# A change to a kernel

A Trainium2 kernel in Tile. Each change is traced through the code before it is run; then its result is given, and at the end why.

## The inputs

From the reference program:

~~~python
D_MODEL = 2048
BATCH = 1
SEQ = 256
DEPTH = 1
DEC_BATCH = 8
DEC_SEQ = 1
PAST_LEN = 1024
PAGE_SIZE = 128
MEM_LEN = 256
CHUNK = 128
G_GROUPS = 8
G_WIDTH = 768
G_GDIM = G_WIDTH // G_GROUPS
SWA_HEADS = 12
SWA_KV = 4
SWA_HD = 64
SWA_WIDTH = SWA_HEADS * SWA_HD
SWA_KV_WIDTH = SWA_KV * SWA_HD
WINDOW = 128
QBLOCK = 128
MEM_HEADS = 4
MEM_HD = 128
MEM_WIDTH = MEM_HEADS * MEM_HD
N_BRANCH = 3
D_FF = 5632
CONV_W = 3
EPS = 1e-6
N_IN = 2 * G_WIDTH + SWA_WIDTH + 2 * SWA_KV_WIDTH + MEM_WIDTH + N_BRANCH * D_MODEL
kernel_name = 'hybrid_gmlp_swa_mem_convffn_step'
_drawn_inputs = setup_inputs
def setup_inputs(seed: int = 0) -> dict:
    key = jax.random.key(seed)
    ks = jax.random.split(key, 32)
    def nrm(k, shape, scale):
        return jax.random.normal(k, shape, jnp.float32) * scale
    win_buf = min(WINDOW, PAST_LEN)
    return {
        'x_prompt': nrm(ks[0], (BATCH, SEQ, D_MODEL), 1.0),
        'x_sample': nrm(ks[1], (DEC_BATCH, DEC_SEQ, D_MODEL), 1.0),
        'cache_swa_k': nrm(ks[2], (DEPTH, DEC_BATCH, win_buf, SWA_KV, SWA_HD), 1.0),
        'cache_swa_v': nrm(ks[3], (DEPTH, DEC_BATCH, win_buf, SWA_KV, SWA_HD), 1.0),
        'cache_mem_k': nrm(ks[4], (DEPTH, DEC_BATCH, MEM_LEN, MEM_HEADS, MEM_HD), 1.0),
        'cache_mem_v': nrm(ks[5], (DEPTH, DEC_BATCH, MEM_LEN, MEM_HEADS, MEM_HD), 1.0),
        'state_conv': nrm(ks[6], (DEPTH, DEC_BATCH, CONV_W - 1, 2 * D_FF), 1.0),
        'mem_prompt': nrm(ks[7], (BATCH, MEM_LEN, D_MODEL), 1.0),
        'norm_mix_g': 1.0 + nrm(ks[8], (DEPTH, D_MODEL), 0.02),
        'w_in': nrm(ks[9], (DEPTH, D_MODEL, N_IN), D_MODEL ** -0.5),
        'gmlp_norm_g': 1.0 + nrm(ks[10], (DEPTH, G_WIDTH), 0.02),
        'gmlp_ws': nrm(ks[11], (DEPTH, G_GROUPS, CHUNK, CHUNK), 0.5 * CHUNK ** -0.5),
        'gmlp_bs': 1.0 + nrm(ks[12], (DEPTH, G_GROUPS, CHUNK), 0.02),
        'attn_sinks': nrm(ks[13], (DEPTH, SWA_HEADS), 0.5),
        'mem_norm_g': 1.0 + nrm(ks[14], (DEPTH, D_MODEL), 0.02),
        'w_mem_kv': nrm(ks[15], (DEPTH, D_MODEL, 2 * MEM_WIDTH), D_MODEL ** -0.5),
        'w_br_g': nrm(ks[16], (DEPTH, G_WIDTH, D_MODEL), G_WIDTH ** -0.5),
        'w_br_a': nrm(ks[17], (DEPTH, SWA_WIDTH, D_MODEL), SWA_WIDTH ** -0.5),
        'w_br_m': nrm(ks[18], (DEPTH, MEM_WIDTH, D_MODEL), MEM_WIDTH ** -0.5),
        'w_out': nrm(ks[19], (DEPTH, D_MODEL, D_MODEL), D_MODEL ** -0.5),
        'norm_ffn_g': 1.0 + nrm(ks[20], (DEPTH, D_MODEL), 0.02),
        'w_up': nrm(ks[21], (DEPTH, D_MODEL, 2 * D_FF), D_MODEL ** -0.5),
        'conv_w': nrm(ks[22], (DEPTH, CONV_W, 2 * D_FF), CONV_W ** -0.5),
        'conv_b': nrm(ks[23], (DEPTH, 2 * D_FF), 0.02),
        'w_down': nrm(ks[24], (DEPTH, D_FF, D_MODEL), D_FF ** -0.5),
        'final_norm_g': 1.0 + nrm(ks[25], (D_MODEL,), 0.02),
    }
def setup_inputs(seed=0):
    import zlib
    import numpy as np
    out = dict(_drawn_inputs(seed))
    spreads = {}
    factors = {'norm_mix_g': 2.766,
     'gmlp_norm_g': 21.27,
     'gmlp_bs': 21.907,
     'attn_sinks': 49.456,
     'mem_norm_g': 21.352,
     'norm_ffn_g': 8.039,
     'conv_b': 10.993,
     'final_norm_g': 20.107,
     'cache_mem_k': 5.028,
     'cache_mem_v': 4.705}
    for name, (base, spread) in spreads.items():
        noise = np.random.default_rng([zlib.crc32(name.encode()), seed]).standard_normal(out[name].shape)
        drawn = base * np.exp(spread * noise) if base else spread * noise
        out[name] = jnp.asarray(drawn.astype(out[name].dtype))
    for name, factor in factors.items():
        out[name] = (out[name] * factor).astype(out[name].dtype)
    return out
~~~

## The kernel

This version passes the check below. Parts that the changes do not touch are left out, as marked.

~~~python
import math
from contextlib import ExitStack
import concourse.bass as bass
import concourse.tile as tile
from concourse import mybir
from concourse.masks import make_identity
from concourse._compat import with_exitstack
F32 = mybir.dt.float32
F32R = mybir.dt.float32r
BF16 = mybir.dt.bfloat16
AF = mybir.ActivationFunctionType
ALU = mybir.AluOpType
AX = mybir.AxisListType
PSUM = bass.MemoryType.PSUM
D = 2048
NP = 256
NS = 8
NT = NP + NS
KB = D // 128
FF = 5632
FB = FF // 128
EPS = 1e-6
QS = 64 ** -0.5
# ... lines 24 to 30 left out
class InOrder:
    def __init__(self, tc, eng):
        self.tc, self.eng, self.prev = tc, eng, None
    def __getattr__(self, name):
        f = getattr(self.eng, name)
        def call(*a, **k):
            r = f(*a, **k)
            if self.prev is not None:
                self.tc.add_manual_dep(r.ins, self.prev.ins.name,
                                       mybir.DependencyInfo(mybir.DependencyClass.NoSync,
                                                            mybir.DependencyReason.DATA), reason="order")
            self.prev = r
            return r
        return call
@with_exitstack
def body(ctx, tc, x_prompt, x_sample, cache_swa_k, cache_swa_v, cache_mem_k, cache_mem_v, state_conv,
         mem_prompt, norm_mix_g, w_in, gmlp_norm_g, gmlp_ws, gmlp_bs, attn_sinks, mem_norm_g, w_mem_kv,
         w_br_g, w_br_a, w_br_m, w_out, norm_ffn_g, w_up, conv_w, conv_b, w_down, final_norm_g,
         slope_col,
         y_prompt, y_sample, o_kp, o_vp, o_ks, o_vs, o_mk, o_mv, o_gp, o_gs, o_cp, o_cs):
    nc = tc.nc
    V, S, T, Y, G = (InOrder(tc, e) for e in (nc.vector, nc.scalar, nc.tensor, nc.sync, nc.gpsimd))
    add_, mul_, sub_ = ALU.add, ALU.mult, ALU.subtract
    cst = ctx.enter_context(tc.tile_pool(name="cst", bufs=1))
    res = ctx.enter_context(tc.tile_pool(name="res", bufs=1))
# ... lines 56 to 66 stand in the diff
        assert slot > clock[0], (slot, clock[0])
        TL.setdefault(slot, []).append(fn)
    def later(n, fn):
        at(clock[0] + n, fn)
    def pump():
        clock[0] += 1
        for fn in TL.pop(clock[0], ()):
            fn()
# ... lines 75 to 128 stand in the diff
    gT = cst.tile([128, 64], F32, name="gT")
    cvT = cst.tile([128, 4, 88], F32, name="cvT")
    r_bc = cst.tile([128, NT], F32, name="r_bc")
# ... lines 132 to 195 stand in the diff
        V.tensor_copy(gT[:, 16:64], tp[:, 0:48])
# ... lines 197 to 203 stand in the diff
        los = [wp.tile([128, 512], F32R, name="wlo", tag="wlo", bufs=6) for _ in range(2)]
        vs = []
        for j in range(2):
            v = (raw[:, j, :n], his[j][:, :n], los[j][:, :n])
            if pairs:
                v = (v[0].rearrange("p (h i d) -> p h i d", h=2, i=3),) + tuple(
                    x.rearrange("p (i h d) -> p h i d", h=2, i=3) for x in v[1:])
            vs.append(v)
        for r, h, l in vs:
# ... lines 213 to 218 stand in the diff
        ws, nxt, pos = {}, 0, 0
        for i, (sp, fn) in enumerate(items):
# ... lines 221 to 252 stand in the diff
                    for j in range(2):
                        kb = 2 * kc + j
                        hi, lo = blk(ws[j][0], m), blk(ws[j][1], m)
                        T.matmul(o, lhsT=hi, rhs=ahi[:, kb, :], start=kb == 0, stop=False)
                        T.matmul(o, lhsT=hi, rhs=alo[:, kb, :], start=False, stop=False)
# ... lines 258 to 265 stand in the diff
            items.append(((lambda raw, kc=kc: load(raw, kc), 128 * nm, pairs), chunk(kc)))
    def wload(w, c0, n, r0=0):
        def load(raw, kc):
            a = r0 + 256 * kc
            Y.dma_start(raw[:, :, :n], w[a:a + 256, c0:c0 + n].rearrange("(j p) n -> p j n", p=128))
        return load
    def r_evac(name, b0, f=None):
        def evac(m, ps):
            if f is None:
                V.tensor_tensor(R[name][:, b0 + m, :], ps, r_bc, op=mul_)
            else:
                V.scalar_tensor_tensor(out=R[name][:, b0 + m, :], in0=ps, scalar=f, in1=r_bc, op0=mul_, op1=mul_)
        return evac
    win = w_in[0]
    def xab():
        return xhi, xlo
    def f6(name, dt=F32):
        R[name] = R["mix"].tile([128, 6, NT], dt, name=name, tag="f6", bufs=5)
        return R[name]
# ... lines 285 to 319 stand in the diff
        if i < 4:
            ml = M["ml", i] = R["me"].tile([128, 2, 512], F32, name="ml", tag="ml", bufs=2)
            Y.dma_start(ml, mem_prompt[0, :, 512 * i:512 * i + 512].rearrange("(t p) f -> p t f", p=128))
    def mem_prep(kc):
        me = R["me"]
        ml = M["ml", kc // 2][:, :, 256 * (kc % 2):256 * (kc % 2) + 256]
        tp = mis_t("mtp")
        for j in range(2):
            for tb in range(2):
                c = 256 * j + 128 * tb
                T.transpose(out=tp[:, c:c + 128], in_=ml[:, tb, 128 * j:128 * j + 128], identity=ident)
        mhi = me.tile([128, 2, 256], F32R, name="mhi", bufs=2)
        mlo = me.tile([128, 2, 256], F32R, name="mlo", bufs=2)
        g = [gT[:, 16 + 2 * kc + j:17 + 2 * kc + j] for j in range(2)]
        for j in range(2):
            S.activation(mhi[:, j, :], tp[:, 256 * j:256 * j + 256], AF.Copy, scale=g[j])
        for j in range(2):
            V.scalar_tensor_tensor(out=mlo[:, j, :], in0=tp[:, 256 * j:256 * j + 256], scalar=g[j], in1=mhi[:, j, :],
                                   op0=mul_, op1=sub_)
        junk = me.tile([128, 256], BF16, name="junk", bufs=1)
        for tb in range(2):
            S.activation(junk, ml[:, tb, :], AF.Square, accum_out=ssm[:, tb, kc:kc + 1])
        M[kc] = (mhi, mlo)
        if kc % 2:
            later(13, lambda: mem_load(kc // 2 + 2))
    def pre_m(kc):
        if kc == 0:
            f4("qmT")
            R["me"] = st_me.enter_context(tc.tile_pool(name="me", bufs=1, side="right"))
# ... lines 349 to 352 left out
    gemm(wload(win, 2816, 512), KB, 4, xab, r_evac("qmT", 0, MS), pre=pre_m)
    def mem_norm():
        vm = sm.tile([128, 2], F32, name="vm", bufs=1)
        def a():
            V.reduce_sum(vm, ssm, axis=AX.X)
            V.tensor_scalar(vm, vm, 1.0 / D, EPS, op0=mul_, op1=add_)
            M["n"] = inv_sqrt(rmm, vm, [128, 2])
            M["n"][0]()
        later(3, a)
        later(6, lambda: M["n"][1]())
    def mem_out(c):
        for tb in range(2):
            tr = slice(128 * tb, 128 * tb + 128)
            a = M["acc"][2 * c + tb]
            if c == 0:
                t = M["mk", tb] = R["me"].tile([128, 512], F32, name="mk", tag="ml", bufs=2)
            else:
                t = R["mv_tm"][:, tb, :]
            if tb == 0:
                V.tensor_scalar(t, a, rmm[:, tb:tb + 1], None, op0=mul_)
            else:
                S.activation(t, a, AF.Copy, scale=rmm[:, tb:tb + 1])
            M["o", c, tb] = ((o_mk, o_mv)[c][0, 0, tr].rearrange("t h d -> t (h d)"), t)
        def st():
            for tb in range(2):
                G.dma_start(*M["o", c, tb])
        later(3, st)
    def mk_trans(tb):
        tp = mis_t("mktp")
        mk = M["mk", tb]
        for h in range(4):
            T.transpose(out=tp[:, 128 * h:128 * h + 128], in_=mk[:, 128 * h:128 * h + 128], identity=ident)
        later(2, lambda: S.copy(R["mkT"][:, :, 128 * tb:128 * tb + 128], tp.rearrange("p (h t) -> p h t", h=4)))
    def mem_chunk(kc, c):
        def mm(ws):
            if kc == 0 and c == 0:
                M["acc"] = [acc_t("macc") for _ in range(4)]
            if c == 0 and kc < 7:
                mem_prep(kc + 1)
                if kc == 6:
                    mem_norm()
            mhi, mlo = M[kc]
            for j in range(2):
                hi, lo = ws[j]
                first, last = kc == 0 and j == 0, kc == 7 and j == 1
                for tb in range(2):
                    a = slice(128 * tb, 128 * tb + 128)
                    o = M["acc"][2 * c + tb]
                    T.matmul(o, lhsT=mhi[:, j, a], rhs=hi, start=first, stop=False)
                    T.matmul(o, lhsT=mhi[:, j, a], rhs=lo, start=False, stop=False)
                    T.matmul(o, lhsT=mlo[:, j, a], rhs=hi, start=False, stop=last)
                    if last and tb == 1:
                        mem_out(c)
                    pump()
        return mm
    for kc in range(8):
        for c in range(2):
            items.append(((lambda raw, kc=kc, c=c: wload(w_mem_kv[0], 512 * c, 512)(raw, kc), 512, False),
                          mem_chunk(kc, c)))
    def after_mem():
        f6("uT")
        f6("vT")
    act(after_mem)
    for c in range(2):
        gemm(wload(win, 384 * c, 384), KB, 3, xab, r_evac("uT", 3 * c))
    for c in range(2):
        gemm(wload(win, 768 + 384 * c, 384), KB, 3, xab, r_evac("vT", 3 * c))
    def plan():
        b0 = clock[0]
        def p(slot, fn, *a):
            at(b0 + slot, (lambda: fn(*a)) if a else fn)
        f6("oa_hi", F32R)
        f6("oa_lo", F32R)
# ... lines 426 to 432 left out
    def mem_closed():
        st_me.close()
        f4("om_hi", F32R)
        f4("om_lo", F32R)
    def conv_plan(p, b):
        sv = state_conv[0].rearrange("b r (n q i) -> q (b r) n i", q=4, i=32)
        st = {}
        def opening():
            s5 = st["p"] = st_s5.enter_context(tc.tile_pool(name="s5", bufs=1))
            st["crow"] = []
            for c in range(4):
                crow = s5.tile([88, 128], F32, name="crow", bufs=4)
                Y.dma_start(crow, (conv_w[0, c] if c < 3 else conv_b[0]).rearrange("(k p) -> k p", p=128))
                st["crow"].append(crow)
            for c in range(2):
                load(c)
        def load(c):
# ... lines 450 to 457 left out
        def rows(c, k):
# ... lines 459 to 480 left out
    def swa_plan(p, b):
        st, A, B = {}, {}, {}
# ... lines 483 to 503 left out
        def kv_tokens():
            kvT = R["kvT"]
# ... lines 506 to 532 left out
        def scores(t):
            q, half, i = heads[t]
            qT, kvT = R["qT"], R["kvT"]
# ... lines 536 to 539 left out
        def biased(t):
# ... lines 541 to 545 left out
            nm = A["nm", t] = sm.tile([128, 2], F32, name="nm")
# ... lines 547 to 549 left out
        def expd(t):
            q, half, i = heads[t]
            h = 6 * q + 3 * half + i
            s, nm = A["s", t], A.pop(("nm", t))
# ... lines 554 to 615 left out
        def load(n, src, b):
# ... lines 617 to 626 left out
            V.tensor_copy(KT[:, :, 128:129], R["kvT"][:, 0:2, 256 + b:257 + b])
# ... lines 628 to 633 left out
        def s_bias(k):
            sS = B["sS", k] = st["s"].tile([128, 129], F32, name="sS", tag="sS", bufs=2)
            V.scalar_tensor_tensor(out=sS, in0=st["Ds"], scalar=st["slc"], in1=B["ps"][:, 0:129], op0=mul_, op1=add_)
            nm = B["nm", k] = sm.tile([128, 1], F32, name="nm1")
            V.reduce_max(nm, sS, axis=AX.X)
            V.tensor_scalar(nm, nm, st["sinkc"], -1.0, op0=ALU.max, op1=mul_)
        def s_exp(k):
            sS, nm = B["sS", k], B["nm", k]
# ... lines 642 to 712 left out
    def mem_plan(p):
        A, st = {}, {}
# ... lines 715 to 721 left out
        def q_store():
            qs = st["k"].tile([8, 512], F32, name="qs")
# ... lines 724 to 744 left out
        def s_max():
            nm = A["nm"] = sm.tile([32, 1], F32, name="nm3", bufs=1)
# ... lines 747 to 755 left out
        def s_back():
            tp = A["st2"] = mis_t("stt2")
            for jb in range(2):
                T.transpose(out=tp[:, 32 * jb:32 * jb + 32], in_=A["pS"][:, 128 * jb:128 * jb + 128],
                            identity=ident[:32, :32])
# ... lines 761 to 809 left out
        def maxed(h):
            nm = A["nm", h] = sm.tile([128, 2], F32, name="nm2", bufs=2)
            V.reduce_max(nm, A["ps", h].rearrange("p (a b) -> p a b", a=2), axis=AX.X)
            V.tensor_scalar(nm, nm, -1.0, None, op0=mul_)
        def expd(h):
            p_ = A["p", h] = st["v"].tile([128, 2, 256], F32, name="p_", tag="p_", bufs=2)
            den = A["d", h] = sm.tile([128, 2], F32, name="den2", bufs=2)
            ps, nm = A.pop(("ps", h)), A["nm", h]
# ... lines 818 to 871 left out
    def gmlp_plan(p, b):
        st, A = {}, {}
# ... lines 874 to 907 left out
        def rows(tb):
            return (128, st["vg"][:, tb, :]) if tb < 2 else (8, st["vs"])
        def v_trans(tb, i):
            n, _ = rows(tb)
            tp = A["v", tb, i] = mis_t("vgtp")
            for k in range(4 - 2 * i):
                T.transpose(out=tp[:n, 128 * k:128 * k + 128], in_=R["vT"][:, 4 * i + k, 128 * tb:128 * tb + n],
                            identity=ident)
# ... lines 916 to 933 left out
        def mix(gp):
# ... lines 935 to 946 left out
        def m_trans(bp):
            tp = A["t", bp] = mis_t("mtp_")
            for k in range(2):
                for tb in range(2):
                    f = 128 * (2 * bp + k)
                    T.transpose(out=tp[:, 256 * k + 128 * tb:256 * k + 128 * tb + 128], in_=st["vg"][:, tb, f:f + 128],
                                identity=ident)
# ... lines 954 to 956 left out
        def s_mix():
            v = st["vs"].rearrange("p (g c) -> p g c", g=8)
            V.tensor_tensor(v, v, st["w00"].unsqueeze(2).to_broadcast([8, 8, 96]), op=mul_)
            V.tensor_tensor(v, v, st["b00"].unsqueeze(2).to_broadcast([8, 8, 96]), op=add_)
        def s_trans():
            tp = A["s"] = mis_t("astp")
            for k in range(6):
                T.transpose(out=tp[:, 8 * k:8 * k + 8], in_=st["vs"][:, 128 * k:128 * k + 128], identity=ident[:8, :8])
        def s_mul():
            V.tensor_tensor(R["uT"][:, :, 256:264], A.pop("s")[:, 0:48].rearrange("p (b t) -> p b t", b=6),
                            R["uT"][:, :, 256:264], op=mul_)
            f6("og_hi", F32R)
            f6("og_lo", F32R)
        def o_hi(i):
            k = slice(2 * i, 2 * i + 2)
            S.copy(R["og_hi"][:, k, :], R["uT"][:, k, :])
        def o_lo(i):
            k = slice(2 * i, 2 * i + 2)
            V.tensor_tensor(R["og_lo"][:, k, :], R["uT"][:, k, :], R["og_hi"][:, k, :], op=sub_)
# ... lines 976 to 985 left out
        for tb in range(3):
# ... lines 987 to 992 left out
        for tb in range(3):
            p(b + 29 + 2 * tb, v_norm, tb)
        p(b + 34, v_store)
        for gp in range(4):
            p(b + 36 + 2 * gp, mix, gp)
# ... lines 998 to 1007 left out
        p(b + 61, st_s1.close)
    def gates(gi):
        for br in range(3):
            def pre(kc, br=br):
                if kc == 0:
                    R["gt", gi, br] = R["gtp%d" % (gi % 2)].tile([128, 4, NT], F32, name="gt", tag="gt")
            def evac(m, ps, br=br):
                gt = R["gt", gi, br]
                V.tensor_tensor(gt[:, m, :], ps, r_bc, op=mul_)
                if m % 2:
                    later(2, lambda: S.activation(gt[:, m - 1:m + 1, :], gt[:, m - 1:m + 1, :], AF.Sigmoid))
            gemm(wload(win, 3328 + D * br + 512 * gi, 512), KB, 4, xab, evac, pre=pre)
    def wload_a(c0):
        def load(raw, kc):
            for j in range(2):
                q, i = (2 * kc + j) // 3, (2 * kc + j) % 3
                for half in range(2):
                    a = 64 * (6 * q + 3 * half + i)
                    Y.dma_start(raw[64 * half:64 * half + 64, j, :], w_br_a[0, a:a + 64, c0:c0 + 512])
        return load
    def open_gt():
        R["gtp1"] = st_gt.enter_context(tc.tile_pool(name="gtp1", bufs=3, side="right"))
    def open_merge():
        drain()
        st_pb.close()
        mg = st_mg.enter_context(tc.tile_pool(name="mg", bufs=1))
        R["m"] = (mg.tile([128, KB, NT], F32R, name="mghi"), mg.tile([128, KB, NT], F32R, name="mglo"))
# ... lines 1035 to 1038 left out
    def branch(gi):
        c0 = 512 * gi
        for br, (ld_, nk, nm) in enumerate(((wload(w_br_g[0], c0, 512), 6, "og"), (wload_a(c0), 6, "oa"),
                                            (wload(w_br_m[0], c0, 512), 4, "om"))):
            def evac(m, ps, br=br):
                g0, gt = R["gt", gi, 0], R["gt", gi, br]
                V.tensor_tensor(gt[:, m, :], ps, gt[:, m, :], op=mul_)
                if br:
                    later(2, lambda: V.tensor_tensor(g0[:, m, :], g0[:, m, :], gt[:, m, :], op=add_))
                if br == 2:
                    hi, lo = (x[:, 4 * gi + m, :] for x in R["m"])
                    later(3, lambda: S.copy(hi, g0[:, m, :]))
                    later(5, lambda: V.tensor_tensor(lo, g0[:, m, :], hi, op=sub_))
            gemm(ld_, nk, 4, lambda nm=nm: (R[nm + "_hi"], R[nm + "_lo"]), evac)
# ... lines 1053 to 1058 left out
    def square(kb):
        if kb == 0:
            S.activation(ssum, xT[:, kb, :], AF.Square)
            return ssum
        sq = sm.tile([128, NT], F32, name="sq", tag="sq", bufs=4)
        S.activation(sq, xT[:, kb, :], AF.Square)
        return sq
    def open_xg():
        R["xg"] = (res.tile([128, KB, NT], F32R, name="xg_hi", tag="xhi"),
                   res.tile([128, KB, NT], F32R, name="xg_lo", tag="xlo"))
    act(open_xg)
    def out_evac(gi):
        def evac(m, ps):
            kb = 4 * gi + m
            x = xT[:, kb, :]
            hi, lo = (t[:, kb, :] for t in R["xg"])
            g = gT[:, 32 + kb:33 + kb]
            V.tensor_tensor(x, ps, x, op=add_)
            def one():
                S.activation(hi, x, AF.Copy, scale=g)
                sq = square(kb)
                if kb:
                    later(2, lambda: G.tensor_tensor(ssum, ssum, sq, op=add_))
                later(2, lambda: V.scalar_tensor_tensor(out=lo, in0=x, scalar=g, in1=hi, op0=mul_, op1=sub_))
            later(1, one)
        return evac
# ... lines 1085 to 1094 stand in the diff
        st_mix.close()
        ff = R["ff"] = ctx.enter_context(tc.tile_pool(name="ff", bufs=1))
        R["a"] = (ff.tile([128, 24, NT], F32R, name="ahi"), ff.tile([128, 24, NT], F32R, name="alo"))
        R["C"] = [ff.tile([128, 4, 32], F32, name="C%d" % i) for i in range(2)]
        R["CT"] = ff.tile([128, 88, 32], F32, name="CT")
        for c in R["C"]:
            G.memset(c, 0.0)
    act(open_ff)
    def taps(n0, ab, st, a0):
        H, t = st["H", ab], st[ab]
        def bias(m):
            n = n0 + m
            S.activation(t[:, m, :], H[:, m, 2:], AF.Identity, scale=cvT[:, 2, n:n + 1], bias=cvT[:, 3, n:n + 1])
        def tap(m, i):
            n = n0 + m
            V.scalar_tensor_tensor(out=t[:, m, 0:256], in0=H[:, m, i:256 + i], scalar=cvT[:, i, n:n + 1],
                                   in1=t[:, m, 0:256], op0=mul_, op1=add_)
        def rows():
            V.tensor_tensor(t[:, :, 256:264], t[:, :, 256:264], P8[:, n0:n0 + 4, :], op=add_)
            G.tensor_copy(R["C"][ab][:, :, 0:10], H[:, :, 256:266])
        def turn():
            V.transpose(R["CT"][:, n0:n0 + 4, :].rearrange("p n i -> p (n i)"),
                        R["C"][ab].rearrange("p n i -> p (n i)"))
        for m in range(4):
            later(1 + 4 * m, lambda m=m: bias(m))
            later(3 + 4 * m, lambda m=m: tap(m, 1))
            later(5 + 4 * m, lambda m=m: tap(m, 0))
        later(18, rows)
        later(21, turn)
        if ab == 0:
# ... lines 1125 to 1127 left out
        for c in range(2):
            o, a = slice(2 * c, 2 * c + 2), slice(a0 + 2 * c, a0 + 2 * c + 2)
            later(20 + 2 * c, lambda o=o: V.tensor_tensor(t[:, o, :], st[0][:, o, :], t[:, o, :], op=mul_))
            later(22 + 2 * c, lambda o=o, a=a: S.copy(ahi[:, a, :], t[:, o, :]))
            later(24 + 2 * c, lambda o=o, a=a: V.tensor_tensor(alo[:, a, :], t[:, o, :], ahi[:, a, :], op=sub_))
    def conv_group(gq, half):
        f0 = 4 * gq if half == 0 else 24 + 4 * gq
        st = {}
        for ab in range(2):
            n0 = f0 + FB * ab
            def pre(kc, ab=ab):
                if kc == 0:
                    st["H", ab] = R["ff"].tile([128, 4, NT + 2], F32, name="H", bufs=2)
                    G.memset(st["H", ab][:, :, 0:2], 0.0)
                    st[ab] = R["ff"].tile([128, 4, NT], F32, name="t", bufs=3)
            def evac(m, ps, n0=n0, ab=ab):
                V.tensor_tensor(st["H", ab][:, m, 2:], ps, r2_bc, op=mul_)
                if m == 3:
                    taps(n0, ab, st, 4 * gq)
            gemm(wload(w_up[0], 128 * n0, 512), KB, 4, lambda: R["xg"], evac, pre=pre)
    def conv_out(half):
        cp = o_cp[0, 0].rearrange("r (n q i) -> q r n i", q=4, i=32)
        cs = o_cs[0, :, 1, :].rearrange("b (n q i) -> q b n i", q=4, i=32)
        f0, n = ((0, 24), (24, 20))[half]
        def part(q, ab):
            ns = slice(f0 + FB * ab, f0 + FB * ab + n)
            G.dma_start(cp[q][:, ns, :], R["CT"][32 * q:32 * q + 2, ns, :])
            G.dma_start(cs[q][:, ns, :], R["CT"][32 * q + 2:32 * q + 10, ns, :])
        for q in range(4):
            for ab in range(2):
                later(4 + 10 * (2 * q + ab), lambda q=q, ab=ab: part(q, ab))
    last_sq = []
    def down(gi, half, nk):
        def pre(kc):
            if kc == 0 and half == 1 and gi == 0:
                R["y"] = res.tile([128, 2, D], F32, name="y_tm", tag="xhi")
            if kc == (nk - 4) // 2 and gi == 0:
# ... lines 1165 to 1171 stand in the diff
            kb = 4 * gi + m
            x = xT[:, kb, :]
            V.tensor_tensor(x, ps, x, op=add_)
            if half == 0:
                return
            yg, g = R["yg"], gT[:, 48 + kb:49 + kb]
            def one():
                sq = square(kb)
                if gi == 3 and m > 1:
                    last_sq.append(sq)
                elif kb:
                    later(2, lambda: G.tensor_tensor(ssum, ssum, sq, op=add_))
                V.tensor_scalar(yg[:, m, :], x[:, 0:NP], g, None, op0=mul_)
                if gi == 3 and m == 0:
                    R["yt"] = [mis_t("ytp") for _ in range(2)]
                if gi == 3 and m < 2:
                    later(3, lambda: y_block(m))
            if gi == 3:
                one()
            else:
                later(1, one)
            if m == 3 and gi < 3:
                for tb in range(2):
                    later(6 + 3 * tb, lambda tb=tb: y_trans(gi, yg, tb))
        gemm(wload(w_down[0], 512 * gi, 512, r0=3072 * half), nk, 4, lambda: R["a"], evac, pre=pre)
    def y_trans(gi, yg, tb):
        tp = mis_t("ytp")
        for m in range(4):
            T.transpose(out=tp[:, 128 * m:128 * m + 128], in_=yg[:, m, 128 * tb:128 * tb + 128], identity=ident)
        dst = R["y"][:, tb, 512 * gi:512 * gi + 512]
        later(2, lambda: V.tensor_copy(dst, tp) if tb else S.copy(dst, tp))
    def y_block(m):
        for tb in range(2):
            T.transpose(out=R["yt"][tb][:, 128 * m:128 * m + 128], in_=R["yg"][:, m, 128 * tb:128 * tb + 128],
                        identity=ident)
# ... lines 1207 to 1215 left out
    ygs = R["ff"].tile([128, NS, KB], F32, name="ygs")
    sbs = R["ff"].tile([128, NS, KB], F32, name="sbs")
    sas = R["ff"].tile([128, NS], F32, name="sas")
    yss = R["ff"].tile([128, 128], F32, name="yss")
    nts = [acc_t("nt") for _ in range(3)]
    nv = sm.tile([128, 3], F32, name="nv_", tag="nv_", bufs=2)
    ry = sm.tile([128, 3], F32, name="ry", bufs=1)
    q2, q3 = last_sq
    def sums(q, start, stop):
        for tb in range(2):
            T.matmul(nts[tb][:, 0:1], lhsT=q[:, 128 * tb:128 * tb + 128], rhs=ones[:, 0:1], start=start, stop=stop)
    def row(t):
        return t.unsqueeze(2).to_broadcast([128, NS, KB])
    V.tensor_tensor(sas, ssum[:, NP:], q2[:, NP:], op=add_)
    V.tensor_tensor(sbs, row(sas), row(q3[:, NP:]), op=add_)
    V.tensor_tensor(ygs.rearrange("p b k -> p k b"), xT[:, :, NP:], gT[:, 48:64].unsqueeze(2).to_broadcast([128, KB, NS]),
                    op=mul_)
    sums(ssum, True, False)
# ... lines 1234 to 1236 left out
    T.matmul(nts[2][:, 0:1], lhsT=sbs.rearrange("p b k -> p (b k)"), rhs=ones[:, 0:1], start=True, stop=True)
    y_block(3)
    yst = mis_t("ystp")
    T.transpose(out=yst[:, 0:128], in_=ygs.rearrange("p b k -> p (b k)"), identity=ident)
    for i in range(3):
        V.tensor_scalar(nv[:, i:i + 1], nts[i][:, 0:1], 1.0 / D, EPS, op0=mul_, op1=add_)
    for f in inv_sqrt(ry, nv, [128, 3]):
        f()
    def block(k, tb):
        c = slice(512 * k, 512 * k + 512)
        return y_tm[:, tb, c], R["yt"][tb] if k == 3 else y_tm[:, tb, c], ry[:, tb:tb + 1], y_prompt[
            0, 128 * tb:128 * tb + 128, c]
    def by_v(k, tb):
        d, src, r, o = block(k, tb)
        V.tensor_scalar(d, src, r, None, op0=mul_)
        Y.dma_start(o, d)
    def by_s(k, tb):
        d, src, r, o = block(k, tb)
        S.activation(d, src, AF.Copy, scale=r)
        Y.dma_start(o, d)
# ... lines 1257 to 1265 left out
    Y.dma_start(y_sample.rearrange("b o (k f) -> (b o k) f", f=128), yss)
_INS = ['x_prompt', 'x_sample', 'cache_swa_k', 'cache_swa_v', 'cache_mem_k', 'cache_mem_v', 'state_conv',
        'mem_prompt', 'norm_mix_g', 'w_in', 'gmlp_norm_g', 'gmlp_ws', 'gmlp_bs', 'attn_sinks', 'mem_norm_g',
# ... lines 1269 to 1273 left out
def kernel(**inputs):
# ... lines 1275 to 1279 left out
    def add(name, a):
        arrays[f"in_{name}_dram"] = a
        args.append(nc.dram_tensor(f"in_{name}_dram", a.shape, mybir.dt.from_np(a.dtype), kind="ExternalInput").ap())
    for name in _INS:
        add(name, np.ascontiguousarray(inputs[name]))
# ... lines 1285 to 1288 left out
    add("slope_col", sc)
    for i, shape in enumerate(_OUTS):
        args.append(nc.dram_tensor(f"out_{i}_dram", shape, F32, kind="ExternalOutput").ap())
# ... lines 1292 to 1295 left out
~~~

## The check

Each version is built for the chip and then run in the instruction-level simulator with its race detector on. The run must end, and the outputs must be finite and agree with the reference within bounds. A version can fail by a data race, a semaphore race, a deadlock, NaN or inf, wrong values, a read of memory that it has not written, or a refusal by the build. The simulator fills memory that was never written with NaN and refuses most reads of bytes that still belong to an earlier tile. Tile gives a tile its slot at its first write; tiles of one tag take their slots in the order in which the code first writes them, while other ready work may be reordered; a deadlock over slots is found when the kernel is built.

## Change 1, to the kernel above

~~~diff
--- before.py
+++ after.py
@@ -56,11 +56,12 @@
     wp = ctx.enter_context(tc.tile_pool(name="wp", bufs=3))
     sm = ctx.enter_context(tc.tile_pool(name="sm", bufs=4))
     psA = ctx.enter_context(tc.tile_pool(name="psA", bufs=4, space=PSUM))
-    psM = ctx.enter_context(tc.tile_pool(name="psM", bufs=4, space=PSUM))
+    st_px = ExitStack()
+    banks = {"mis": st_px.enter_context(tc.tile_pool(name="psX", bufs=2, space=PSUM))}
     def acc_t(name="acc"):
         return psA.tile([128, 512], F32, name=name, tag="acc")
     def mis_t(name="mis"):
-        return psM.tile([128, 512], F32, name=name, tag="mis")
+        return banks["mis"].tile([128, 512], F32, name=name, tag="mis")
     TL = {}
     clock = [0]
     def at(slot, fn):
@@ -75,54 +76,46 @@
     def drain():
         while TL:
             pump()
+    def newton(dst, y, t, v):
+        V.scalar_tensor_tensor(out=t, in0=y, scalar=-0.5, in1=y, op0=mul_, op1=mul_)
+        V.tensor_tensor(t, t, v, op=mul_)
+        V.scalar_tensor_tensor(out=dst, in0=t, scalar=1.5, in1=y, op0=add_, op1=mul_)
     def inv_sqrt(dst, v, shape):
         y = sm.tile(shape, F32, name="rs_y", tag="rs_y%d" % shape[1], bufs=2)
         t = sm.tile(shape, F32, name="rs_t", tag="rs_t%d" % shape[1], bufs=2)
         def a():
-            S.activation(y, v, AF.Sqrt)
-        def b():
-            V.reciprocal(y, y)
-            V.scalar_tensor_tensor(out=t, in0=y, scalar=-0.5, in1=y, op0=mul_, op1=mul_)
-            V.tensor_tensor(t, t, v, op=mul_)
-            V.scalar_tensor_tensor(out=dst, in0=t, scalar=1.5, in1=y, op0=add_, op1=mul_)
-        return a, b
-    def token_norm(srcs, out):
+            S.activation(y, v, AF.Ln)
+            S.activation(y, y, AF.Exp, scale=-0.5)
+        return a, lambda: newton(dst, y, t, v)
+    def token_norm(src, dst):
         st = {}
         def a():
             tp = st["tp"] = mis_t("ntp")
-            for tb in range(3):
-                np_ = 128 if tb < 2 else 8
-                for i, q in enumerate(srcs):
-                    T.matmul(tp[:np_, tb:tb + 1], lhsT=q[:, 128 * tb:128 * tb + np_], rhs=ones[:, 0:1],
-                             start=i == 0, stop=i == len(srcs) - 1)
-            v = st["v"] = sm.tile([128, 3], F32, name="nv_", tag="nv_", bufs=2)
-            G.memset(v, 1.0)
+            T.matmul(tp[:, :NT], lhsT=ones, rhs=src, start=True, stop=True)
         def b():
-            tp, v = st["tp"], st["v"]
-            V.tensor_scalar(v[:, 0:2], tp[:, 0:2], 1.0 / D, EPS, op0=mul_, op1=add_)
-            V.tensor_scalar(v[:8, 2:3], tp[:8, 2:3], 1.0 / D, EPS, op0=mul_, op1=add_)
-            st["f"] = inv_sqrt(out, v, [128, 3])
-            st["f"][0]()
-        return a, b, lambda: st["f"][1]()
-    def spread(r, dst):
-        st = {}
-        def a():
-            dg = st["dg"] = sm.tile([128, NT], F32, name="dg", tag="sq", bufs=4)
-            V.tensor_scalar(dg[:, 0:128], ident, r[:, 0:1], None, op0=mul_)
-            V.tensor_scalar(dg[:, 128:256], ident, r[:, 1:2], None, op0=mul_)
-            V.tensor_scalar(dg[:8, 256:264], ident[:8, :8], r[:8, 2:3], None, op0=mul_)
-        def b():
-            tp, dg = mis_t("stp"), st["dg"]
-            T.matmul(tp[:, 0:256], lhsT=ones, rhs=dg[:, 0:256], start=True, stop=True)
-            T.matmul(tp[:, 256:264], lhsT=ones[:8, :], rhs=dg[:8, 256:264], start=True, stop=True)
-            V.tensor_copy(dst, tp[:, :NT])
-        return a, b
+            v = st["v"] = sm.tile([128, NT], F32, name="nvb", tag="sq", bufs=4)
+            y = st["y"] = sm.tile([128, NT], F32, name="nyb", tag="sq", bufs=4)
+            V.tensor_scalar(v, st["tp"][:, :NT], 1.0 / D, EPS, op0=mul_, op1=add_)
+            S.activation(y, v, AF.Ln)
+            S.activation(y, y, AF.Exp, scale=-0.5)
+        def c():
+            newton(dst, st["y"], dst, st["v"])
+        return a, b, c
+    st_ld = ExitStack()
+    ld = st_ld.enter_context(tc.tile_pool(name="ld", bufs=1, side="right"))
+    xls = [ld.tile([128, 2, 256], F32, name="xl%d" % i) for i in range(8)]
+    xs = ld.tile([128, 128], F32, name="xs")
+    gm = ld.tile([128, 128], F32, name="gm")
+    grow = ld.tile([48, 128], F32, name="grow")
+    ones = cst.tile([128, 128], F32, name="ones")
+    G.memset(ones, 1.0)
+    G.memset(gm, 0.0)
+    S.dma_start(gm[0:16, :], norm_mix_g[0].rearrange("(k p) -> k p", p=128))
+    S.dma_start(xs, x_sample.rearrange("b o (k f) -> (b o k) f", f=128))
     ident = cst.tile([128, 128], F32, name="ident")
     make_identity(nc, ident)
-    ones = cst.tile([128, 128], F32, name="ones")
-    G.memset(ones, 1.0)
     warm = cst.tile([128, 1], F32, name="warm")
-    S.activation(warm, ones[:, 0:1], AF.Sqrt)
+    S.activation(warm, ones[:, 0:1], AF.Ln)
     xT = res.tile([128, KB, NT], F32, name="xT")
     xhi = res.tile([128, KB, NT], F32R, name="xhi", tag="xhi")
     xlo = res.tile([128, KB, NT], F32R, name="xlo", tag="xlo")
@@ -132,64 +125,82 @@
     r2_bc = cst.tile([128, NT], F32, name="r2_bc")
     P8 = cst.tile([128, 88, 8], F32, name="P8")
     ssum = cst.tile([128, NT], F32, name="ssum")
-    rx = cst.tile([128, 3], F32, name="rx")
     ST = cst.tile([128, 2, 32], F32, name="ST")
     pTs = cst.tile([128, 2, 32], F32, name="pTs")
     ssm = cst.tile([128, 2, 8], F32, name="ssm")
     rmm = cst.tile([128, 2], F32, name="rmm")
-    R, M, held = {}, {}, {}
-    st_ld, st_mix, st_pb, st_me, st_gt, st_s2, st_s2p, st_s3k, st_s3v, st_s1, st_s5, st_mg = (
-        ExitStack() for _ in range(12))
-    ld = st_ld.enter_context(tc.tile_pool(name="ld", bufs=1))
-    xls = [ld.tile([128, 2, 256], F32, name="xl%d" % i) for i in range(8)]
-    xs = ld.tile([8, D], F32, name="xs")
-    gm = ld.tile([16, 128], F32, name="gm")
-    grow = ld.tile([48, 128], F32, name="grow")
+    R, M = {}, {}
+    st_mix, st_pb, st_me, st_gt, st_s2, st_s2p, st_s3k, st_s3v, st_s1, st_s5, st_mg = (
+        ExitStack() for _ in range(11))
+    NP_ = slice(0, NP)
+    NS_ = slice(NP, NT)
     def x_load(i):
         Y.dma_start(xls[i], x_prompt[0, :, 256 * i:256 * i + 256].rearrange("(t p) f -> p t f", p=128))
-        if i == 0:
-            Y.dma_start(gm, norm_mix_g[0].rearrange("(k p) -> k p", p=128))
-            Y.dma_start(xs, x_sample[:, 0, :])
         if i == 7:
             for j, g in enumerate((mem_norm_g[0], norm_ffn_g[0], final_norm_g)):
                 Y.dma_start(grow[16 * j:16 * j + 16, :], g.rearrange("(k p) -> k p", p=128))
-    def x_parts(k0):
-        if k0 == 0:
-            tp = mis_t("gtp")
-            T.transpose(out=tp[:, 0:16], in_=gm, identity=ident[:16, :16])
-            V.tensor_copy(gT[:, 0:16], tp[:, 0:16])
-        xl = xls[k0 // 2]
-        tps = []
+    def x_trans(i):
+        tp = mis_t("xtp")
         for j in range(2):
-            kb = k0 + j
-            tp = mis_t("xtp")
-            js = slice(128 * j, 128 * j + 128)
-            T.transpose(out=tp[:, 0:128], in_=xl[:, 0, js], identity=ident)
-            T.transpose(out=tp[:, 128:256], in_=xl[:, 1, js], identity=ident)
-            T.transpose(out=tp[:, 256:264], in_=xs[:, 128 * kb:128 * kb + 128], identity=ident[:8, :8])
-            tps.append(tp[:, :NT])
-        for j in range(2):
-            S.activation(xhi[:, k0 + j, :], tps[j], AF.Copy, scale=gT[:, k0 + j:k0 + j + 1])
-        for j in range(2):
-            V.scalar_tensor_tensor(out=xlo[:, k0 + j, :], in0=tps[j], scalar=gT[:, k0 + j:k0 + j + 1],
-                                   in1=xhi[:, k0 + j, :], op0=mul_, op1=sub_)
-        return tps
-    def x_kept(k0, tps):
-        S.copy(xT[:, k0, :], tps[0])
-        V.tensor_copy(xT[:, k0 + 1, :], tps[1])
-        sq = [sm.tile([128, NT], F32, name="sq", tag="sq", bufs=4) if k0 + j else ssum for j in range(2)]
-        S.activation(sq[0], tps[0], AF.Square)
-        if k0 < KB - 2:
-            G.tensor_tensor(sq[1], xT[:, k0 + 1, :], xT[:, k0 + 1, :], op=mul_)
+            for t in range(2):
+                c = 256 * j + 128 * t
+                T.transpose(out=tp[:, c:c + 128], in_=xls[i][:, t, 128 * j:128 * j + 128], identity=ident)
+        return tp
+    def x_hi(E, k, tp):
+        g, src = gT[:, k:k + 1], tp[:, 256 * (k % 2):256 * (k % 2) + 256]
+        if E is S:
+            S.activation(xhi[:, k, NP_], src, AF.Copy, scale=g)
         else:
-            S.activation(sq[1], tps[1], AF.Square)
-        E = G if k0 < KB - 2 else V
-        if k0:
-            E.tensor_tensor(ssum, ssum, sq[0], op=add_)
-        E.tensor_tensor(ssum, ssum, sq[1], op=add_)
-    def x_pair(k0):
-        if k0 < KB:
-            x_kept(k0, x_parts(k0))
+            V.tensor_scalar(xhi[:, k, NP_], src, g, None, op0=mul_)
+    def x_lo(k, tp):
+        V.scalar_tensor_tensor(out=xlo[:, k, NP_], in0=tp[:, 256 * (k % 2):256 * (k % 2) + 256], scalar=gT[:, k:k + 1],
+                               in1=xhi[:, k, NP_], op0=mul_, op1=sub_)
+    def x_kept(i, tp):
+        pair = tp.rearrange("p (j t) -> p j t", j=2)
+        V.tensor_copy(xT[:, 2 * i:2 * i + 2, NP_], pair)
+        sq = ld.tile([128, 512], F32, name="sqx", bufs=2)
+        S.activation(sq, tp, AF.Square)
+        def add():
+            if i == 0:
+                G.tensor_tensor(ssum[:, NP_], sq[:, 0:256], sq[:, 256:512], op=add_)
+            else:
+                for j in range(2):
+                    G.tensor_tensor(ssum[:, NP_], ssum[:, NP_], sq[:, 256 * j:256 * j + 256], op=add_)
+        later(1, add)
+    def x_pair(i):
+        tp = x_trans(i)
+        for k in (2 * i, 2 * i + 1):
+            x_hi(S, k, tp)
+        for k in (2 * i, 2 * i + 1):
+            x_lo(k, tp)
+        later(1, lambda: x_kept(i, tp))
+    def x_start():
+        wake = acc_t("wake")
+        for _ in range(8):
+            T.matmul(wake[:, 0:128], lhsT=ones, rhs=ones, start=True, stop=True)
+        tx = mis_t("xstp")
+        T.transpose(out=tx[:, 128:256], in_=gm, identity=ident)
+        tp = x_trans(0)
+        T.transpose(out=tx[:, 0:128], in_=xs, identity=ident)
+        for _ in range(8):
+            T.matmul(wake[:, 0:128], lhsT=ones, rhs=ones, start=True, stop=True)
+        rows = tx[:, 0:128].rearrange("p (b k) -> p k b", k=KB)
+        gx = ld.tile([128, KB, NS], F32, name="gx")
+        V.tensor_copy(gT[:, 0:16], tx[:, 128:144])
+        x_hi(S, 0, tp)
+        V.tensor_tensor(gx, rows, gT[:, 0:16].unsqueeze(2).to_broadcast([128, KB, NS]), op=mul_)
+        V.tensor_copy(xT[:, :, NS_], rows)
+        S.copy(xhi[:, :, NS_], gx)
+        x_lo(0, tp)
+        V.tensor_tensor(xlo[:, :, NS_], gx, xhi[:, :, NS_], op=sub_)
+        def second():
+            x_hi(V, 1, tp)
+            x_lo(1, tp)
+        def kept():
+            x_kept(0, tp)
+            G.tensor_tensor(gx, xT[:, :, NS_], xT[:, :, NS_], op=mul_)
+            later(4, lambda: V.reduce_sum(ssum[:, NS_], gx.rearrange("p k b -> p b k"), axis=AX.X))
+        return second, kept
     def gains():
         tp = mis_t("gtp")
         T.transpose(out=tp[:, 0:48], in_=grow, identity=ident[:48, :48])
@@ -197,7 +208,7 @@
     items = []
     def act(fn):
         items.append((None, fn))
-    def split(load, n, pairs):
+    def split(load, n, pairs, between=None):
         raw = wp.tile([128, 2, 512], F32, name="raw", tag="raw", bufs=4)
         load(raw)
         his = [wp.tile([128, 512], F32R, name="whi", tag="whi", bufs=6) for _ in range(2)]
@@ -213,6 +224,8 @@
             S.copy(h, r)
         for r, h, l in vs:
             V.tensor_tensor(l, r, h, op=sub_)
+            if between and r is vs[0][0]:
+                between()
         return list(zip(his, los))
     def run():
         chunks = [i for i, it in enumerate(items) if it[0]]
@@ -221,32 +234,29 @@
             if sp is None:
                 fn()
                 continue
-            look = pos + (0 if pos == 0 else 1 if pos < 4 else 2)
+            look = pos + (1 if pos < 4 else 2)
             while nxt < len(chunks) and nxt <= look:
+                between = None
                 if nxt == 0:
-                    wake = mis_t("wake")
-                    for _ in range(5):
-                        T.matmul(wake[:, 0:128], lhsT=ones, rhs=ones, start=True, stop=True)
                     x_load(0)
-                    held["x"] = x_parts(0)
-                    for _ in range(3):
-                        T.matmul(wake[:, 0:128], lhsT=ones, rhs=ones, start=True, stop=True)
-                ws[chunks[nxt]] = split(*items[chunks[nxt]][0])
+                    between, kept = x_start()
+                    at(3, kept)
+                ws[chunks[nxt]] = split(*items[chunks[nxt]][0], between=between)
                 nxt += 1
-                if nxt < 8:
-                    x_load(nxt)
+                if nxt % 2 == 0 and nxt < 16:
+                    x_load(nxt // 2)
             fn(ws.pop(i))
             pos += 1
     def blk(t, m):
         return t[:, 128 * m:128 * m + 128]
-    def gemm(load, nkb, nm, ab, evac, pairs=False, pre=None, mid=None, banks=None):
+    def gemm(load, nkb, nm, ab, evac, pairs=False, pre=None):
         st = {}
         def chunk(kc):
             def mm(ws):
                 if pre:
                     pre(kc)
                 if kc == 0:
-                    st["acc"] = banks() if banks else [acc_t() for _ in range(nm)]
+                    st["acc"] = [acc_t() for _ in range(nm)]
                 ahi, alo = ab()
                 for m in range(nm):
                     o = st["acc"][m][:, :NT]
@@ -258,8 +268,6 @@
                         T.matmul(o, lhsT=lo, rhs=ahi[:, kb, :], start=False, stop=kb == nkb - 1)
                     if kc == nkb // 2 - 1:
                         evac(m, o)
-                    if mid and m == 0:
-                        mid(kc)
                     pump()
             return mm
         for kc in range(nkb // 2):
@@ -285,35 +293,49 @@
     def f4(name, dt=F32):
         R[name] = R["mix"].tile([128, 4, NT], dt, name=name, tag="f4", bufs=3)
         return R[name]
-    def pre_q0(kc):
-        if kc == 0:
-            x_kept(0, held.pop("x"))
-            x_pair(2)
-    def open_mix():
-        st_ld.close()
-        R["mix"] = st_mix.enter_context(tc.tile_pool(name="mix", bufs=1))
-        pb = st_pb.enter_context(tc.tile_pool(name="pb", bufs=1))
-        R["kvT"] = pb.tile([128, 4, NT], F32, name="kvT")
-        R["mkT"] = pb.tile([128, 4, 256], F32, name="mkT")
-        R["mv_tm"] = pb.tile([128, 2, 512], F32, name="mv_tm")
-        f6("qT")
-        for m in range(3):
-            r_evac("qT", 0, QS)(m, held[m])
-    def x_norm():
-        a, b, c = token_norm([ssum], rx)
-        d, e = spread(rx, r_bc)
-        later(1, a)
-        later(2, b)
-        later(5, c)
-        later(5, d)
-        later(8, e)
-        later(9, gains)
-        later(10, open_mix)
-    gemm(wload(win, 1536, 384), KB, 3, xab, held.__setitem__, pairs=True, pre=pre_q0,
-         mid=lambda kc: kc and x_pair(2 * kc + 2))
-    act(x_norm)
-    gemm(wload(win, 1536 + 384, 384), KB, 3, xab, r_evac("qT", 3, QS), pairs=True,
-         banks=lambda: [acc_t(), mis_t("acc_"), mis_t("acc_")])
+    R["mix"] = st_mix.enter_context(tc.tile_pool(name="mix", bufs=1))
+    pb = st_pb.enter_context(tc.tile_pool(name="pb", bufs=1))
+    R["kvT"] = pb.tile([128, 4, NT], F32, name="kvT")
+    R["mkT"] = pb.tile([128, 4, 256], F32, name="mkT")
+    R["mv_tm"] = pb.tile([128, 2, 512], F32, name="mv_tm")
+    f6("qT")
+    qs = {}
+    def q_chunk(kc, h):
+        parts = ((0, 0), (1, 0), (0, 1))
+        triple = [(m, j, p) for m in range(3) for j in range(2) for p in parts]
+        def mm(ws):
+            if kc == 0 and h == 0:
+                qs["ws"] = ws
+                qs["acc"] = [acc_t() for _ in range(4)] + [
+                    banks["mis"].tile([128, 512], F32, name="acc_", tag="acc_") for _ in range(2)]
+                todo = [(ws, 0, m, 0, p) for p in parts for m in range(3)]
+            elif kc == 0:
+                todo = [(w, g, m, j, p) for w, g, j in ((ws, 1, 0), (qs.pop("ws"), 0, 1), (ws, 1, 1)) for m in range(3)
+                        for p in parts]
+            else:
+                todo = [(ws, h, *t) for t in triple]
+            for w, g, m, j, (a, b) in todo:
+                last = kc == 7 and (j, a, b) == (1, 0, 1)
+                o = qs["acc"][3 * g + m][:, :NT]
+                T.matmul(o, lhsT=blk(w[j][b], m), rhs=xab()[a][:, 2 * kc + j, :], start=kc + j + a + b == 0, stop=last)
+                if last:
+                    r_evac("qT", 3 * g, QS)(m, o)
+                qs["n"] = qs.get("n", 0) + 1
+                if qs["n"] % 6 == 0:
+                    pump()
+            if kc == 7 and h == 1:
+                st_px.close()
+                banks["mis"] = ctx.enter_context(tc.tile_pool(name="psM", bufs=4, space=PSUM))
+        return mm
+    for kc in range(8):
+        for h in range(2):
+            items.append(((lambda raw, kc=kc, h=h: wload(win, 1536 + 384 * h, 384)(raw, kc), 384, True), q_chunk(kc, h)))
+    for i in range(1, 8):
+        at(5 * i - 3, lambda i=i: x_pair(i))
+    for slot, f in zip((37, 38, 41), token_norm(ssum, r_bc)):
+        at(slot, f)
+    at(52, gains)
+    at(54, st_ld.close)
     gemm(wload(win, 2304, 512), KB, 4, xab, r_evac("kvT", 0))
     act(lambda: plan())
     def mem_load(i):
@@ -1085,10 +1107,8 @@
     for gi in range(4):
         gemm(wload(w_out[0], 512 * gi, 512), KB, 4, lambda: R["m"], out_evac(gi))
     def open_ff():
-        a, b, c = token_norm([ssum], rx)
-        d, e = spread(rx, r2_bc)
-        later(3, lambda: S.activation(warm, ones[:, 0:1], AF.Sqrt))
-        for f, n in ((a, 7), (b, 9), (c, 12), (d, 13), (e, 16)):
+        later(3, lambda: S.activation(warm, ones[:, 0:1], AF.Ln))
+        for n, f in zip((7, 9, 12), token_norm(ssum, r2_bc)):
             later(n, f)
         st_mg.close()
         st_gt.close()
@@ -1165,7 +1185,7 @@
                 drain()
                 conv_out(half)
             if kc == 2 and half == 1 and gi == 3:
-                S.activation(warm, ones[:, 0:1], AF.Sqrt)
+                S.activation(warm, ones[:, 0:1], AF.Ln)
             if kc == 0 and half == 1:
                 R["yg"] = R["ff"].tile([128, 4, NP], F32, name="yg", bufs=2)
         def evac(m, ps):
~~~

### Trace

1. The diff in order.
   - Pools: `psM` (4 banks) becomes `psX` with `bufs=2`, reached through `banks["mis"]`.
   - Norm helpers: `inv_sqrt` moves from Sqrt and reciprocal to Ln and Exp. `token_norm` now does one `ones` matmul over [128, 264] and writes `dst` directly; `spread` goes.
   - `ld` moves to side right and opens earlier. `xs` and `gm` become [128,128], loaded on the Scalar queue.
   - `rx` and `held` go.
   - `x_parts` is replaced by `x_trans`, `x_hi`, `x_lo`, `x_kept`, `x_pair` and `x_start`, which touch `xls[i]`, `xhi`, `xlo`, `xT`, `ssum` and tag `mis`.
   - `split` gains `between`.
   - `run` changes its lookahead, and issues `x_load(nxt // 2)` on even `nxt`.
   - `gemm` loses `mid` and `banks`.
   - The two q gemms become 16 items through `q_chunk`, with tag `acc_`. `x_pair`, the norm, `gains` and `st_ld.close` go on clock slots.
   - `open_ff` uses the new norm; the `warm` calls become Ln.

2. PSUM count. `psA` holds 4 banks. `psX` has tags `mis` and `acc_`, 2 slots each, so 4 more: 8 in all, the full 16 KiB per partition. `q_chunk` takes 4 `acc` and 2 `acc_`. The `wake` tile from `acc_t` is a fifth tile of tag `acc`, written before the four accumulators; its last access is a matmul in `x_start`, so its slot frees before the fourth accumulator needs it. `psX` is closed at kc 7, h 1 and `psM` opens 4 banks there. Banks fit.

3. Does anything use `psX` after its close? Matmuls per q item: item 0 builds 3 parts × 3 m = 9; item 1 builds 3 groups × 3 m × 3 parts = 27; each other item builds 18. The total is 9 + 27 + 14 × 18 = 288, and `if qs["n"] % 6 == 0: pump()` gives 48 pumps. The norm callbacks sit at slots 37, 38 and 41, before 48. `gains` at 52 calls `mis_t` after the switch and takes `psM`. This closes.

4. Is `r_bc` written before the q evacuation? `token_norm`'s `c` writes `dst` at slot 41. Item 14 (kc 7, h 0) starts at n = 9 + 27 + 12 × 18 = 252, clock 42. Its first `last` falls on the 6th matmul, n = 258, after slot 41. `newton(dst, st["y"], dst, st["v"])` writes `dst` as scratch before reading it. Ordered.

5. Operands of the new sample path. The x_sample rows arrive as (b k) by 128 on all 128 partitions, and `T.transpose(out=tx[:, 0:128], in_=xs, identity=ident)` yields [f, (b k)]; the rearrangement "p (b k) -> p k b" is right. `gm` is memset over 128 rows before rows 0 to 15 are loaded, so its transpose reads written bytes. Both `mul` inputs for `gx` do not lie in PSUM: `rows` is PSUM and `gT` is SBUF, which the Trainium skill allows (at most one tensor input from PSUM for VectorE). `G.tensor_tensor` on `ssum`, `sq` and `gx` touches only SBUF.

6. Does `between` run once? In `split`, the loop is `for r, h, l in vs`, and `r is vs[0][0]` holds on the first trip, since the tuple keeps the same object. `second` then writes xhi and xlo of block 1. Item 0 reads only j = 0 of kc 0; block 1 is first read in item 1, after. Closed.

7. Who writes `xls[i]` before `x_trans(i)` reads it? The only writer is `x_load(i)`. `x_load(0)` precedes `x_start`. The others come from `if nxt % 2 == 0 and nxt < 16: x_load(nxt // 2)`, after `nxt += 1`. The lookahead is `pos + (1 if pos < 4 else 2)`.
   - pos 0: look 1, nxt goes 0 to 2; `x_load(1)` is issued.
   - pos 1: look 2, nxt 3.
   - pos 2: look 3, nxt 4; `x_load(2)`.
   - pos 3: look 4, nxt 5; no load.
   - pos 4: look 6, nxt 6 then 7; `x_load(3)` is issued at 6.

8. When do the readers fire? `at(5 * i - 3, lambda i=i: x_pair(i))` gives slots 2, 7, 12, 17, 22, 27 and 32. Clock by item:
   - item 0, n 1 to 9: clock 1.
   - item 1, n 10 to 36: clocks 2 to 6. Slot 2 runs `x_pair(1)`, after `x_load(1)`. Good.
   - item 2, n 37 to 54: clocks 7 to 9. Slot 7 runs `x_pair(2)`; `x_load(2)` was issued as pos 2 began. Good.
   - item 3, n 55 to 72: clocks 10, 11, 12. The pump at n = 72 is inside item 3, so slot 12 runs `x_pair(3)` while pos is 3.

   `x_load(3)` is issued only as pos 4 begins, after item 3 has returned. Thus the transposes `in_=xls[3][:, t, ...]` come before the only write of `xls[3]` in the code's order.

9. Can anything else pump less, or load earlier? The whole `run` loop, `q_chunk`, `pump` and `at` are printed; nothing else calls `x_load`, and `split` and `x_start` do not pump. The q items are the first chunks, `pos` starts at 0, and the opening chunk carries `x_load(0)`. Could Tile reorder the load ahead? Dependencies follow traced order: a write traced after a read becomes a write-after-read, so the DMA waits for the transposes.

10. The later trips. For i ≥ 4, `x_load(i)` needs nxt = 2i, at pos 2i − 3, which begins at clock 6i − 9.
    - i = 4: load at 15, read at 17. Good.
    - i = 5: load at 21, read at 22. Good.
    - i = 6: pos 9 begins after n = 162, clock 27; slot 27 fires on the last pump of item 8, before it. Read first.
    - i = 7: pos 11 begins at clock 33; the read is at slot 32. Read first.

    So xls 3, 6 and 7 are all read before any write, independent of any schedule.

11. Remaining places, briefly. `x_pair(i)` writes xhi at slot 5i − 3 while item 2i starts at clock 6i, so the matmuls follow it. `x_kept` at slot 3 uses `sqx` with `bufs=2`, and its `add` runs one slot later. `inv_sqrt`'s other callers still receive two functions. Ln and Exp can share a table set, by the Trainium skill's account. `st_ld.close` at 54 follows `gains` at 52. No further fault shows.

12. Weighing. The certain finding is that `x_pair(3)`, and again 6 and 7, transposes a load tile that nothing has written at that point. This should appear as a read of unwritten memory, either when the tile without a slot is accessed or in the simulator. A build refusal over the unallocated tile, or NaN carried onward, are the next likeliest faces of the same fault.

Verdict before the run: it reads memory that it has not written, or goes out of bounds (chance of passing: 4 in 100).

### Result

The version produced NaN or inf.

~~~text
NonfiniteError: xtp_322 has 32768 nan elements, 100%
~~~

## Trying a fix

Steps 7 to 10 found this fault. Likely `xtp_322` is the `mis` tile of `x_pair(3)`: `x_hi` reads 256 columns on 128 partitions, 32768 elements, all NaN from unwritten `xls[3]`. A repair must trace loads 3, 6 and 7 before their reads, which now stand at slots 12, 27 and 32.

~~~diff
--- before.py
+++ after.py
@@ -244,6 +244,6 @@
                 ws[chunks[nxt]] = split(*items[chunks[nxt]][0], between=between)
                 nxt += 1
-                if nxt % 2 == 0 and nxt < 16:
-                    x_load(nxt // 2)
+                if nxt < 8:
+                    x_load(nxt)
             fn(ws.pop(i))
             pos += 1
~~~

Loads 1 and 2 are now traced at pos 0, load 3 at pos 1, and loads 4 to 7 by the start of pos 4, clock 12, while `x_pair(4)` comes at 17. Every read follows its write. Each `xls[i]` is a separate tile, so the space total is unchanged. The Sync queue has more transfers ahead of early weight loads, yet no slot wait turns back on itself. A numerical fault hidden by the NaN remains the chief risk. Chance of passing: 88 in 100.

The patched version passed the check.

The run confirms that loading at each `nxt` below 8 lets the version pass in the simulator; the patched version was not run on a chip. It cures the fault: every `xls[i]` is now written before its transposes read it. It gives up the change's spacing of one x load per two weight chunks and restores the old condition of one per chunk, now under the change's lookahead; the rest of the change stays. The pass does not show which tile's read raised the NaN report. The printed code shows no other place to mend.

## Why change 1 failed

Tile's rule decides the case: dependencies follow traced order, so a load traced after a read waits for that read instead of feeding it. Before the change, loads and readers both went by item: `if nxt < 8:` had traced load kc + 1 before item kc ran, and `pre_q0` and `mid` read that block inside item kc. A chip would presumably transpose whatever bytes that SBUF held into `xhi`, `xlo` and `xT`, giving wrong outputs (inferred, not run).

The trace in hindsight. The cause was reached before the run. Steps 7, 8 and 10 decided it, and they hold. Step 12 has the cause right but ranks its face wrongly: it and the verdict put a reported read of unwritten memory first and NaN only among the next likeliest, while the run ended in NaN and the build accepted the kernel. That run stopped there, so the later norm steps are settled only by the patched version, which differs in the load schedule alone. No second fault showed.

To carry over. When a change moves loads to a lookahead counter and their readers to clock slots, convert both to one clock for every index, including a reader on an item's last pump, and check that each load is traced before its read.
